# A change to a kernel

A Trainium2 kernel in raw Bass. Each change is traced through the code before it is run; then its result is given, and at the end why.

## The inputs

From the reference program:

~~~python
D_MODEL = 1024
BATCH = 1
SEQ = 1024
DEPTH = 2
N_A = max(1, DEPTH // 2)
N_B = DEPTH - N_A
D_RNN = 1280
RNN_BLOCKS = 10
RNN_BW = D_RNN // RNN_BLOCKS
CONV_WIDTH = 4
LRU_C = 8.0
N_HEADS = 8
QK_NOPE = 128
QK_ROPE = 64
V_DIM = 128
KV_RANK = 256
Q_RANK = 384
ROPE_THETA = 10000.0
Q_BLOCK = 128
ATTN_SCALE = (QK_NOPE + QK_ROPE) ** -0.5
EPS = 1e-6
DA_HEADS = 8
DA_HEAD_DIM = 64
DA_WIDTH = DA_HEADS * 2 * DA_HEAD_DIM
SSD_WIDTH = D_MODEL
SSD_HEAD_DIM = 64
SSD_HEADS = SSD_WIDTH // SSD_HEAD_DIM
SSD_GROUPS = 2
SSD_STATE = 128
SSD_CONV = 4
SSD_CHUNK = 128
SSD_CONV_DIM = SSD_WIDTH + 2 * SSD_GROUPS * SSD_STATE
SW_HEADS = 16
SW_KV_HEADS = 2
SW_GQ = SW_HEADS // SW_KV_HEADS
SW_HEAD_DIM = 64
SW_WIDTH = SW_HEADS * SW_HEAD_DIM
SW_KV_WIDTH = SW_KV_HEADS * SW_HEAD_DIM
WINDOW = 128
EPS_2 = 1e-5
N_EVEN = (DEPTH + 1) // 2
N_ODD = DEPTH // 2
EVEN_IN = 4 * DA_WIDTH + SSD_WIDTH + SSD_CONV_DIM + SSD_HEADS
ODD_IN = 2 * SW_WIDTH + 2 * SW_KV_WIDTH
def setup_inputs(seed=0):
    out = dict(first_inputs(seed))
    for name, value in second_inputs(seed + 1).items():
        if name != "x":
            out[name + "_2"] = value
    return out
def setup_inputs(seed=0):
    import zlib
    import numpy as np
    out = dict(_drawn_inputs(seed))
    spreads = {}
    factors = {'norm_a': 4.263,
     'b_rg': 8.0,
     'b_ig': 8.0,
     'norm_kv': 8.0,
     'kv_norm': 8.0,
     'norm_b': 8.0,
     'q_norm': 8.0,
     'norm_a_2': 2.871,
     'conv_b_a_2': 3.682,
     'ssd_norm_a_2': 4.879,
     'lambda_q1_a_2': 4.699,
     'lambda_k1_a_2': 8.0,
     'subln_a_2': 8.0,
     'norm_c_2': 8.0,
     'b_in_c_2': 5.678,
     'final_norm_2': 22.661,
     'd_skip_a_2': 7.371,
     'sinks_c_2': 36.39}
    for name, (base, spread) in spreads.items():
        noise = np.random.default_rng([zlib.crc32(name.encode()), seed]).standard_normal(out[name].shape)
        drawn = base * np.exp(spread * noise) if base else spread * noise
        out[name] = __import__('jax').numpy.asarray(drawn.astype(out[name].dtype))
    for name, factor in factors.items():
        out[name] = (out[name] * factor).astype(out[name].dtype)
    return out
~~~

## The kernel

This version passes the check below. Parts that the changes do not touch are left out, as marked.

~~~python
from contextlib import ExitStack
import numpy as np
import concourse.bass as bass
from concourse import mybir
from concourse.alu_op_type import AluOpType as ALU
F32 = mybir.dt.float32
F32R = mybir.dt.float32r
ACT = mybir.ActivationFunctionType
AX = mybir.AxisListType
P = 128
S = 1024
HALF = 512
D = 1024
DT = D // P
QT = S // P
QG = 2 * P
RNN_TILES = 10
MLA_HEADS, Q_KT, KV_KT = 8, 3, 2
# ... lines 19 to 22 left out
SSD_HEADS, HD = 16, 64
CONV_TILES, Z_TILES = 12, 8
SW_PAIRS = 8
# ... lines 26 to 46 left out
class Core:
# ... lines 48 to 51 left out
    def sem(self, name):
        return self.ctx.enter_context(self.nc.semaphore(name))
    def sems(self, prefix, names):
        s = {n: self.nc.alloc_semaphore(name=f"{prefix}_{n}") for n in names.split()}
        self.stage_sems += s.values()
        return s
# ... lines 58 to 63 left out
        self.sp = self.pe = self.act = self.dve = self.pool = None
    def sync(self, program):
        self.sp = program
# ... lines 67 to 98 left out
    def __init__(self, eng, sem, per=0, b=0):
        self.eng, self.sem, self.base, self.n = eng, sem, per * b, 0
# ... lines 101 to 106 left out
def as_f32(ap):
    return ap.bitcast(F32)
class Tile:
    def __init__(self, j0, h, per, i):
        self.slot = (j0 + h) % 2
        self.before = (j0 + h) // 2 + (per // 2) * i
        self.first = isinstance(self.before, int) and self.before == 0
def load_ahead(sp, k, j0, h, per, i, further=0, shift=None):
# ... lines 115 to 119 left out
def split_hi(act, k, t, width=DT * P):
    act.wait_ge(k.w_loaded[t.slot], t.before * 16 + 16)
    if not t.first:
        act.wait_ge(k.tile_done[t.slot], t.before)
    act.activation(k.w_hi_sb[:, t.slot, 0:width], k.w_raw[:, t.slot, 0:width],
                   ACT.Copy).then_inc(k.w_hi[t.slot], 1)
def split_lo(dve, k, t, width=DT * P):
    dve.wait_ge(k.w_hi[t.slot], t.before + 1)
    dve.tensor_tensor(k.w_lo_sb[:, t.slot, 0:width], k.w_raw[:, t.slot, 0:width],
                      as_f32(k.w_hi_sb[:, t.slot, 0:width]), ALU.subtract).then_inc(k.w_lo[t.slot], 1)
# ... lines 130 to 137 left out
def multiply_part(pe, k, t, acc, kt, kts, wk0=0, x0=0):
    w = slice((wk0 + kt) * P, (wk0 + kt + 1) * P)
    for n in range(2):
        mm = three_passes(pe, bank(acc, n), k.w_hi_sb[:, t.slot, w], k.w_lo_sb[:, t.slot, w],
                          bank(k.xh[:, x0 + kt, :], n), bank(k.xl[:, x0 + kt, :], n), kt == 0, kt == kts - 1)
    return mm
def multiply(pe, k, t, acc, kts, wk0=0, x0=0, operand=None):
    for kt in range(kts):
        if operand is not None:
            pe.wait_ge(operand[0], operand[1] + kt + 1)
        mm = multiply_part(pe, k, t, acc, kt, kts, wk0, x0)
    return mm
STATS = "ss v sd chain diag rb"
def stats_pe_sum(pe, k, s, b, ss, inv, squares_sum=None):
    sq = k.stat_sq if squares_sum is None else squares_sum
# ... lines 153 to 155 left out
        mm = pe.matmul(ss[:, t:t + 1], sq[:, t * P:(t + 1) * P], k.inv_col[:, inv:inv + 1],
                       start=True, stop=True)
# ... lines 158 to 161 left out
        mm = pe.matmul(bank(rb, n), k.ones[:, :], bank(k.stat_diag, n), start=True, stop=True)
# ... lines 163 to 167 left out
    v, sd, r, u = (k.stat[:, n, :] for n in range(4))
    dve.wait_ge(s["ss"], b + 1)
    dve.tensor_scalar(v, ss[:, 0:QT], eps, None, ALU.add).then_inc(s["v"], 1)
    link = Link(dve, s["chain"], 5, b)
# ... lines 172 to 185 left out
    sq = e.enter_context(nc.sbuf_tensor("begin_sq", [P, 2, S], F32))
# ... lines 187 to 206 left out
        for kt in range(DT):
# ... lines 208 to 270 left out
        self.k, self.y0, self.raw, self.totals = k, y0, raw, totals
        self.j0, self.split = k.tile, 0
        self.s = k.sems(prefix, " ".join(f"in{n}" for n in range(len(raw))) + " hi lo")
    def tile(self, q):
        return Tile(self.j0, q, 2, 0)
# ... lines 276 to 304 left out
def project_halves(k, c, prefix, y0, kts, after, out=None, gain=None, begun=None, own=None):
    nc = k.nc
    j0, extra = k.tile, kts - DT
# ... lines 308 to 318 left out
    def sb(name, shape, dt=F32):
        return c.enter_context(nc.sbuf_tensor(prefix + "_" + name, shape, dt))
    own = own or {}
    if "raw" in own:
        raw = own["raw"]
    else:
        whole = sb("raw", [P, 8, HALF])
        raw = [whole[:, n, :] for n in range(8)]
    n_raw = len(raw)
    sq = own["sq"] if "sq" in own else sb("sq", [P, 4, HALF])
# ... lines 329 to 333 left out
    if double:
        sum2 = own["sum2"] if "sum2" in own else sb("sum2", [P, S])
        sq2 = own["sq2"] if "sq2" in own else sb("sq2", [P, 4, HALF])
        gg, st = sb("gg", [P, DT]), sb("st", [P, 6, QT])
# ... lines 338 to 362 left out
    def tile(q):
        return Tile(j0, q, 2, 0)
# ... lines 365 to 374 left out
    def sums(h, n=0):
        at = HALF + 16 * h + HS * n
        return k.acc[:, 1, at:at + HS]
# ... lines 378 to 401 left out
    def operand_high(act, q):
        h, d = divmod(q, kts)
        y, sem, value = source(q)
        act.wait_ge(sem, value)
        if gain is None:
            act.activation(high[d][:, half(h)], y, ACT.Copy).then_inc(s["hi"], 1)
        else:
            act.activation(high[d][:, half(h)], y, ACT.Identity,
                           scale=k.vec[:, VEC[gain] + d:VEC[gain] + d + 1]).then_inc(s["hi"], 1)
    def operand_low(dve, q):
        h, d = divmod(q, kts)
        y = source(q)[0]
        dve.wait_ge(s["hi"], q - q0 + 1)
        if gain is None:
            dve.tensor_tensor(low[d][:, half(h)], y, as_f32(high[d][:, half(h)]), ALU.subtract).then_inc(s["lo"], 1)
        else:
            dve.scalar_tensor_tensor(out=low[d][:, half(h)], in0=y, scalar=k.vec[:, VEC[gain] + d:VEC[gain] + d + 1],
                                     in1=as_f32(high[d][:, half(h)]), op0=ALU.mult, op1=ALU.subtract
                                     ).then_inc(s["lo"], 1)
# ... lines 421 to 425 left out
    def _(sp):
        def load_y(q):
            h, d = divmod(q, kts)
            n = q - q0
            if n >= n_raw:
                sp.wait_ge(s["lo"], n - n_raw + 1)
            sp.dma_start(raw[n % n_raw], k.y_dram[y0 + d][:, half(h)]).then_inc(s[f"in{n % n_raw}"], 16)
# ... lines 433 to 626 left out
    def _(dve):
# ... lines 628 to 631 left out
        def statistics(h):
            at = slice(HS * h, HS * h + HS)
            dve.wait_ge(s["ss"], h + 1)
            if not double:
                v, sd, r, u = (k.stat[:, n, at] for n in range(4))
# ... lines 637 to 739 left out
        link(dve.scalar_tensor_tensor(out=p, in0=p, scalar=c, in1=w, op0=ALU.add, op1=ALU.mult))
    link(dve.scalar_tensor_tensor(out=p, in0=p, scalar=1.0, in1=u, op0=ALU.add, op1=ALU.mult))
    link(dve.tensor_scalar(p, p, 2.0, None, ALU.mult))
    link(dve.scalar_tensor_tensor(out=out, in0=x, scalar=0.0, in1=p, op0=ALU.max, op1=ALU.add))
class Ahead:
    count = 6
    def __init__(self, k, c):
        def sb(name, shape, dt=F32):
            return c.enter_context(k.nc.sbuf_tensor("out_a_" + name, shape, dt))
        self.raw = sb("raw", [P, RNN_TILES - 1, HALF])
# ... lines 750 to 752 left out
def rglru(k, d, const, rows, ahead, factor):
    nc = k.nc
    j0 = k.tile
# ... lines 756 to 759 left out
    def sb(name, cols=S, dt=F32):
        return d.enter_context(nc.sbuf_tensor("rnn_" + name, [P, cols], dt))
# ... lines 762 to 847 left out
    def _(act):
        def front(b):
            x = x_tile(b)
            act.wait_ge(k.acc_free[x.slot], x.before + 1)
            if b >= 2:
                act.wait_ge(s["bi"], b - 1)
            act.activation(conv_x(b), u[:, 3:S + 3], ACT.Identity, scale=col("conv_w", 30 + b),
                           bias=col("conv_b", b)).then_inc(s["conv"], 1)
# ... lines 856 to 898 left out
    def _(dve):
# ... lines 900 to 927 left out
        def front(b):
            x = x_tile(b)
            dve.wait_ge(k.tile_done[x.slot], x.before + 1)
            dve.tensor_tensor(u[:, 3:S + 3], k.acc[:, x.slot, :], factor[:, :], ALU.mult
                              ).then_inc(k.acc_free[x.slot], 1)
            dve.wait_ge(s["conv"], b + 1)
            link = Link(dve, s["taps"], 3, b)
            for tap in (2, 1, 0):
                link(dve.scalar_tensor_tensor(out=conv_x(b), in0=u[:, tap:tap + S], scalar=col("conv_w", 10 * tap + b),
                                              in1=conv_x(b), op0=ALU.mult, op1=ALU.add))
# ... lines 938 to 1013 left out
def mla_inputs(k, c, ka, kb, rope, tables):
    nc = k.nc
    j0 = k.tile
    gate0 = KV_KT + 1 + Q_KT
    count = gate0 + MLA_HEADS
# ... lines 1019 to 1021 left out
    def sb(name, shape):
        return c.enter_context(nc.sbuf_tensor("mlai_" + name, shape, F32))
    ckv, cq = sb("ckv", [P, KV_KT, S]), sb("cq", [P, Q_KT, S])
    sq, sum_q = sb("sq", [P, 2, S]), sb("sum_q", [P, S])
    t12 = c.enter_context(nc.sbuf_tensor("mlai_t12", [64, 2, S], F32))
# ... lines 1027 to 1031 left out
    def tile(h):
        return Tile(j0, h, 2, 0)
# ... lines 1034 to 1050 left out
    def _(pe):
# ... lines 1052 to 1076 left out
        front = 3
# ... lines 1078 to 1193 left out
def mla_heads(k, c, ka, kb, rope, ready, kept):
    nc = k.nc
    store_last, kept = kept
    j0, row0 = k.tile, k.shift + k.tile
# ... lines 1198 to 1201 left out
    def sb(name, shape, dt=F32):
        return c.enter_context(nc.sbuf_tensor("mlah_" + name, shape, dt))
# ... lines 1204 to 1218 left out
    first = {"v": k.aux[:, 0, :], "r": k.aux[:, 1, :], "q": k.acc[:, 0, :], "k": k.acc[:, 1, :]}
# ... lines 1220 to 1223 left out
    def index(name, b):
        return tiles.index((name, b)) if b < MLA_HEADS else len(tiles) + MLA_ORDER.index(name)
    def tile(name, b):
        return Tile(j0, index(name, b), 2, 0)
# ... lines 1228 to 1274 left out
        def units(name, b, between=None):
# ... lines 1276 to 1300 left out
        def scores(b, t, between=None):
# ... lines 1302 to 1399 left out
    def _(act):
# ... lines 1401 to 1443 left out
        for b in range(MLA_HEADS):
            more = b < last
            for t in range(QT):
# ... lines 1447 to 1463 left out
                if not more and t == 7:
                    act.wait_ge(k.tile_done[begun.tile(0).slot], begun.tile(0).before + 1)
                    split_hi(act, k, begun.tile(2))
# ... lines 1467 to 1488 left out
    def _(dve):
        def maximum(b, t):
            N = QT * b + t
            st = k.att[:, :, t % 2, 0:1]
# ... lines 1493 to 1496 left out
        def norm(b, t):
            N = QT * b + t
            st = k.att[:, :, t % 2, 0:1]
# ... lines 1500 to 1520 left out
        def rotate(b, part):
            t, at = tile("r", b - b % 2), 64 * (b % 2)
            turned, raw = t12[:, 0, :], t12[:, 1, :]
# ... lines 1524 to 1597 left out
        split_lo(dve, k, begun.tile(2))
# ... lines 1599 to 1609 left out
def differential_attention(k, d, tables):
    nc = k.nc
    per = 4
    j0, shift = k.tile, k.shift
    k.tile += per * DA_HEADS
    s = k.sems("da", "tab_k tab_q kbr qbr qbh kac kbl half freed vtr vals tanh y_out stored sq v sd chain scaled turned "
                     "s_full top shifted exp rec p pt pth pv y")
    def sb(name, shape, dt=F32):
        return d.enter_context(nc.sbuf_tensor("da_" + name, shape, dt))
    o = sb("o", [P, 2, S])
    qa, qb, ka, kb = (sb(n, [P, 2, S], F32R) for n in ("qa", "qb", "ka", "kb"))
    vt, v, both, g = (sb(n, [P, S]) for n in ("vt", "v", "both", "g"))
# ... lines 1622 to 1643 left out
        load_ahead(sp, k, j0, 2, per, 0, shift=shift)
# ... lines 1645 to 1899 left out
    def _(dve):
# ... lines 1901 to 1923 left out
        def maximum(b, t):
            for m in range(2):
                st = k.att[:, :, t % 2, m:m + 1]
# ... lines 1927 to 1931 left out
        def softmax(b, t):
            nk = att_keys(t)
            st = k.att[:, :, t % 2, :]
# ... lines 1935 to 1948 left out
        def statistics(b):
            v_, sd, r, u = (k.stat[:, n, :] for n in range(4))
# ... lines 1951 to 1970 left out
        first = k.vec[64:128, VEC["slope8"]:VEC["slope8"] + 1]
# ... lines 1972 to 2007 left out
def heads_and_ssd(k, tables):
    with ExitStack() as c:
# ... lines 2010 to 2013 left out
        steps = step_sizes_and_z(k, m)
        chunks = ssd_chunks(k, m)
        e0, e1 = (m.e[:, n, :, :].rearrange("p (n h) l -> p n (h l)", n=4) for n in range(2))
        own = {"raw": [e[:, n, :] for e in (e0, e1) for n in range(4)], "sq": m.work[:, 6 * S:8 * S].rearrange("p (n c) -> p n c", n=4),
               "tmp": m.work[:, 0:2 * S].rearrange("p (n c) -> p n c", n=4), "free": ((m.s["sq"], 2 * QT),),
               "first": (m.s["first"], DT), "load": m, "sequential": True}
        together(k, heads, conv, steps, chunks, project_halves(k, c, "out_ssd", DT, DT, "c2", gain="ssd_norm", own=own))
class Chunks:
    def __init__(self, k, c):
# ... lines 2023 to 2029 stand in the diff
        self.xbc, self.e = sb("xbc", [P, 2, CONV_TILES, P]), sb("e", [P, 2, SSD_HEADS, P])
        self.zc, self.dg = sb("zc", [P, Z_TILES, P]), sb("dg", [P, DT, P])
# ... lines 2032 to 2041 stand in the diff
        sp.dma_start(self.xbc[:, b % 2, :, :], self.k.g_dram.rearrange("t p s -> p t s")[:, :, self.tokens(b)]
                     ).then_inc(self.s[f"in_x{b % 2}"], 16)
    def load_z(self, sp, b):
        sp.dma_start(self.zc[:, :, :], self.k.z_dram.rearrange("t p s -> p t s")[:, :, self.tokens(b)]
                     ).then_inc(self.s["in_z"], 16)
    def load_c(self, sp, b):
# ... lines 2048 to 2057 stand in the diff
        dve.tensor_tensor(e, e, self.tab[:, b, 1, :].unsqueeze(2).to_broadcast([P, SSD_HEADS, P]),
                          ALU.subtract).then_inc(self.s["e1"], 1)
    def decays(self, act, b):
        ef = self.e[:, b % 2, :, :].rearrange("p h l -> p (h l)")
        act.wait_ge(self.s["e1"], b + 1)
        act.activation(ef, ef, ACT.Relu, scale=-1.0).then_inc(self.s["e2"], 1)
        act.wait_ge(self.s["e2"], b + 1)
        act.activation(ef, ef, ACT.Exp, scale=-1.0).then_inc(self.s["e"], 1)
def conv_tiles(k, m):
    nc = k.nc
    j0, iters = k.tile, CONV_TILES // 2
# ... lines 2069 to 2081 left out
        def tile(i, h):
            if not isinstance(i, int):
                load_ahead(sp, k, j0, h, 2, i, shift=m.shift)
            sp.wait_ge(s["y"], 2 * i + h + 1)
            sp.dma_start(k.g_dram[bass.ds(2 * i + h, 1)].rearrange("a p c -> (a p) c"), y[:, :]
                         ).then_inc(s["stored"], 16)
# ... lines 2088 to 2098 left out
        def tile(i, h):
            t, b = Tile(j0, h, 2, i), 2 * i + h
            act.wait_ge(k.tile_done[t.slot], t.before + 1)
            if not isinstance(i, int) or h:
                act.wait_ge(s["y"], b)
            act.activation(u[:, 3:S + 3], k.acc[:, t.slot, :], ACT.Copy)
            act.activation(xc[:, :], k.acc[:, t.slot, :], ACT.Identity,
                           scale=k.vec[:, bass.ds(VEC["conv_w2"] + 36 + b, 1)],
                           bias=k.vec[:, bass.ds(VEC["conv_b2"] + b, 1)]).then_inc(k.acc_free[t.slot], 1)
            if not isinstance(i, int) or h:
                split_hi(act, k, Tile(j0, h + 2, 2, i))
            act.wait_ge(s["taps"], 3 * b + 3)
            act.activation(tg[:, :], xc[:, :], ACT.Tanh).then_inc(s["tanh"], 1)
# ... lines 2112 to 2117 left out
        def tile(i, h):
            t, b = Tile(j0, h, 2, i), 2 * i + h
            dve.wait_ge(k.acc_free[t.slot], t.before + 1)
            link = Link(dve, s["taps"], 3, b)
            for tap in (2, 1, 0):
                link(dve.scalar_tensor_tensor(out=xc[:, :], in0=u[:, tap:tap + S],
                                              scalar=k.vec[:, bass.ds(VEC["conv_w2"] + 12 * tap + b, 1)],
                                              in1=xc[:, :], op0=ALU.mult, op1=ALU.add))
            if not isinstance(i, int) or h:
                split_lo(dve, k, Tile(j0, h + 2, 2, i))
            dve.wait_ge(s["tanh"], b + 1)
            if not isinstance(i, int) or h:
                dve.wait_ge(s["stored"], 16 * b)
            dve.scalar_tensor_tensor(out=y[:, :], in0=tg[:, :], scalar=1.0, in1=xc[:, :],
                                     op0=ALU.add, op1=ALU.mult).then_inc(s["y"], 1)
        dve.memset(u[:, 0:3], 0.0).then_inc(s["edge"], 1)
        dve.wait_ge(s["edge"], 1)
        tiles(dve, tile)
# ... lines 2136 to 2145 stand in the diff
    block = Stage()
    x, neg, mag, e, u, v, p, da, cs, cst = (wk[:, n, :] for n in range(10))
    a = k.small16[:, :]
    t_dt = Tile(j0, 0, 2, 0)
    def by_chunk(ap):
# ... lines 2151 to 2168 stand in the diff
            t = z_tile(i, h)
            load_ahead(sp, k, j0, 1 + h, 2, i, shift=m.shift)
            sp.wait_ge(k.acc_free[t.slot], t.before + 1)
            sp.dma_start(k.z_dram[bass.ds(2 * i + h, 1)].rearrange("a p c -> (a p) c"), z[:, h, :]
                         ).then_inc(s[f"stored{h}"], 16)
        def store_cs():
            sp.wait_ge(s["cst"], 1)
# ... lines 2176 to 2187 stand in the diff
    def _(pe):
# ... lines 2189 to 2195 stand in the diff
                mm = pe.transpose(k.aux[:, 0, q * P:(q + 1) * P], raw[:, q * P:(q + 1) * P], k.ident[:, :])
            mm.then_inc(s["turned"], 1)
        def sums():
            pe.wait_ge(s["da"], 1)
            pe.matmul(k.aux[:, 1, 0:w], k.triu[:, :], da, start=True, stop=True)
            pe.matmul(k.aux[:, 1, HALF:HALF + w], k.ones[:, :], da, start=True, stop=True).then_inc(s["cs"], 1)
        def turn_sums():
            pe.wait_ge(s["csc"], 1)
# ... lines 2204 to 2217 stand in the diff
            act.wait_ge(s["mag"], 1)
            act.activation(e, mag, ACT.Exp, scale=-1.0).then_inc(s["e"], 1)
        def exp_sums():
            act.wait_ge(s["diff"], 1)
# ... lines 2222 to 2232 stand in the diff
            link(dve.tensor_copy(by_chunk(x), k.aux[:, 0, :].rearrange("p (c h) -> p c h", h=P)[:, :, 0:SSD_HEADS]))
            softplus_front(link, dve, x, neg, mag).then_inc(s["mag"], 1)
            dve.wait_ge(s["e"], 1)
            softplus_back(link, dve, x, e, u, v, p, neg)
            link(dve.tensor_copy(tab[:, :, 0, :], by_chunk(neg)))
            dve.wait_ge(s["ea"], 1)
# ... lines 2239 to 2241 left out
        def sums():
            dve.wait_ge(s["cs"], 1)
            dve.tensor_copy(cs, k.aux[:, 1, 0:w]).then_inc(s["neg"], 1)
            dve.wait_ge(s["neg"], 1)
            dve.tensor_copy(tab[:, :, 1, :], by_chunk(cs)).then_inc(s["csc"], 1)
            dve.tensor_copy(tab[:, :, 4, :], by_chunk(k.aux[:, 1, HALF:HALF + w])).then_inc(s["neg"], 1)
            dve.wait_ge(s["neg"], 2)
            dve.wait_ge(s["csc"], 1)
            dve.tensor_tensor(tab[:, :, 3, :], tab[:, :, 4, :], tab[:, :, 1, :], ALU.subtract).then_inc(s["diff"], 1)
        def copy_sums():
            dve.wait_ge(s["turned"], 2)
            dve.tensor_copy(cst, k.aux[:, 0, 0:w]).then_inc(s["cst"], 1)
        dve.memset(raw[:, :], 0.0).then_inc(s["zero"], 1)
        dve.wait_ge(k.tile_done[t_dt.slot], t_dt.before + 1)
        dve.wait_ge(s["zero"], 1)
# ... lines 2257 to 2263 stand in the diff
    k.tile += DT
    s, tab, xbc, e, zc, dg, btok, cbm, st = m.s, m.tab, m.xbc, m.e, m.zc, m.dg, m.btok, m.cbm, m.st
    last = QT - 1
    xs, xdt, xdd, h, hd, yt = (m.work[:, n * S:(n + 1) * S] for n in range(6))
    yy = m.work[:, 6 * S:8 * S].rearrange("p (n c) -> p n c", n=2)
    tz, zs = k.stat_sq, k.stat_diag
    block = Stage()
    z6, z7 = Tile(j0, -2, 2, 0), Tile(j0, -1, 2, 0)
    px, pz, pb = k.acc[:, z6.slot, :], k.acc[:, z7.slot, :], k.aux[:, 0, :]
# ... lines 2273 to 2279 left out
    def tile(j):
        return Tile(j0, j, 2, 0)
    @block.sync
    def _(sp):
        def store(b):
            sp.wait_ge(s["yt"], b + 1)
# ... lines 2286 to 2302 stand in the diff
                m.load_c(sp, b + 2)
            if b == last:
                sp.wait_ge(s["yd"], last)
                sp.wait_ge(s["stored"], 16 * (QT // 2))
# ... lines 2307 to 2312 left out
        for q in range(4, 8):
            m.load_half(sp, q)
        store(last)
        sp.wait_ge(s["stored"], 16 * QT)
# ... lines 2317 to 2338 stand in the diff
                mm = pe.transpose(pz[:, t * P:(t + 1) * P], yy[:, b % 2, t * P:(t + 1) * P], k.ident[:, :])
            mm.then_inc(s["turned"], 1)
        def carried(b, g):
            x = xbc[:, b % 2, :, :]
# ... lines 2343 to 2349 left out
        def project(j, n, kts):
            t = tile(j)
            if kts[0] == 0:
                if n:
                    pe.wait_ge(s["added"], j + 1)
                else:
                    wait_tile(pe, k, t)
                    if j:
                        pe.wait_ge(k.acc_free[tile(j - 1).slot], tile(j - 1).before + 1)
            for kt in kts:
                if not j and not n:
                    pe.wait_ge(s["ylo"], kt + 1)
                w = slice(kt * P, (kt + 1) * P)
                mm = three_passes(pe, pu, k.w_hi_sb[:, t.slot, w], k.w_lo_sb[:, t.slot, w],
                                  bank(k.xh[:, kt, :], n), bank(k.xl[:, kt, :], n), kt == 0, kt == DT - 1)
            if kts[-1] == DT - 1:
                mm.then_inc(k.tile_done[t.slot] if n else s["first"], 1)
        early, late = range(DT // 2), range(DT // 2, DT)
        def turn_gate(b):
            pe.wait_ge(s["in_z"], 16 * b + 16)
            if b >= 2:
                pe.wait_ge(s["yt"], b - 1)
            if not b:
                pe.wait_ge(k.acc_free[z7.slot], z7.before + 1)
            for t in range(8):
                mm = pe.transpose(pz[:, t * P:(t + 1) * P], zc[:, t, :], k.ident[:, :])
            mm.then_inc(s["tz"], 1)
        def states(b):
            pe.wait_ge(s["btok"], b + 1)
            pe.wait_ge(s["cbm"], b + 1)
            pe.wait_ge(s["xdd"], b + 1)
            for g in range(2):
                mm = pe.matmul(bank(pb, g), btok[:, g * P:(g + 1) * P], bank(xdd, g), start=True, stop=True)
            mm.then_inc(s["st"], 1)
        def diagonal(b):
            x = xbc[:, b % 2, :, :]
            pe.wait_ge(s["xs"], b + 1)
            pe.wait_ge(s["xdt"], b + 1)
            pe.wait_ge(s["g"], b + 1)
            pe.wait_ge(s["dg"], 1)
            for t in range(DT):
                pe.matmul(px[:, t * P:(t + 1) * P], x[:, t, :], dg[:, t, :], start=True, stop=False)
                for n in (2 * t, 2 * t + 1):
# ... lines 2393 to 2407 stand in the diff
            carried(b, 0)
            project(b, 0, early)
            carried(b, 1)
            if b < last:
                states(b)
# ... lines 2413 to 2416 left out
            project(b, 1, early)
            if b < last:
                front(b + 1)
            project(b, 1, late)
        pe.wait_ge(s["yt"], last)
        turn_output(last)
# ... lines 2423 to 2440 stand in the diff
            if b:
                act.wait_ge(s["stored"], 16 * b)
            act.activation(yt, pz, ACT.Copy).then_inc(s["yt"], 1)
        def squares(b):
            act.wait_ge(s["yy"], b + 1)
            for g in range(2):
                act.activation(tz[:, g * HALF:(g + 1) * HALF], yy[:, b % 2, g * HALF:(g + 1) * HALF], ACT.Square,
                               accum_out=st[:, b % 2, 0, g:g + 1]).then_inc(s["sq"], 1)
        def root(b):
            act.wait_ge(s["v"], b + 1)
            act.activation(st[:, b % 2, 2, :], st[:, b % 2, 1, :], ACT.Sqrt).then_inc(s["sd"], 1)
        def gate(b):
            act.wait_ge(s["tz"], b + 1)
# ... lines 2454 to 2472 stand in the diff
            if b < last:
                m.decays(act, b + 1)
            squares(b)
# ... lines 2476 to 2481 left out
    def _(pool):
        d = k.row[:, ROW["d_skip"]:ROW["d_skip"] + SSD_HEADS].rearrange("p (t e) -> p t e", e=2)
        pool.tensor_tensor(dg[:, :, :].rearrange("p t (e l) -> p t e l", l=HD),
                           k.ident[:, :].rearrange("p (e l) -> p e l", l=HD).unsqueeze(1).to_broadcast([P, DT, 2, HD]),
                           d.unsqueeze(3).to_broadcast([P, DT, 2, HD]), ALU.mult).then_inc(s["dg"], 1)
        for b in range(QT):
# ... lines 2488 to 2493 stand in the diff
                if b:
                    pool.wait_ge(s["st"], b)
                pool.tensor_tensor(heads(xdd), heads(xdt), head_col(b, 3), ALU.mult
                                   ).then_inc(s["xdd"], 1)
            if 0 < b < last:
                pool.wait_ge(s["h"], b)
                if b == 1:
                    pool.wait_ge(s["ylo"], DT)
# ... lines 2502 to 2516 stand in the diff
            if n:
                dve.wait_ge(k.tile_done[t.slot], t.before + 1)
            else:
                dve.wait_ge(s["first"], j + 1)
            dve.tensor_tensor(r, pu, r, ALU.add).then_inc(k.acc_free[t.slot] if n else s["added"], 1)
# ... lines 2522 to 2527 left out
        def variance(b):
            dve.wait_ge(s["sq"], 2 * b + 2)
            dve.tensor_scalar(st[:, b % 2, 1, :], st[:, b % 2, 0, :], 1.0 / HALF, EPS2, ALU.mult, ALU.add
                              ).then_inc(s["v"], 1)
        def norm(b):
            v, sd, r, u = (st[:, b % 2, n, :] for n in range(1, 5))
            dve.wait_ge(s["sd"], b + 1)
            newton(Link(dve, s["rms"], 5, b), dve, v, sd, r, u)
# ... lines 2536 to 2548 stand in the diff
                dve.wait_ge(s["yy"], b)
            dve.scalar_tensor_tensor(out=zs[:, :], in0=tz[:, :], scalar=1.0, in1=pz,
                                     op0=ALU.add, op1=ALU.mult).then_inc(s["zs"], 1)
        def state(b):
            dve.wait_ge(s["st"], b + 1)
# ... lines 2554 to 2557 left out
            else:
                dve.tensor_copy(h, pb).then_inc(s["h"], 1)
        def summed(b):
            y = yy[:, b % 2, :]
            dve.wait_ge(s["yd"], b + 1)
            if b:
# ... lines 2564 to 2570 stand in the diff
            dve.wait_ge(s["y2"], b + 1)
# ... lines 2572 to 2598 stand in the diff
            if b < last:
                state(b)
                m.differences(dve, b + 1)
            split_lo(dve, k, tile(b + 1))
            summed(b)
            times_gate(b)
# ... lines 2605 to 2611 stand in the diff
def window_attention(k, c, d, const):
    nc = k.nc
    per, iters = 4, SW_PAIRS // 2
    j0, shift = k.tile, k.shift
    k.tile += 2 + 2 * SW_PAIRS
    s = k.sems("sw", "table dist kah kac kal kbc vtr vhi vals qah qal dgh dgl graw tanh gate s_full top m shifted "
                     "sinkd exp sum rec p pt pth ptl pv y stored")
    def sb(name, shape, dt=F32R):
        return c.enter_context(nc.sbuf_tensor("sw_" + name, shape, dt))
# ... lines 2621 to 2626 left out
    st = sb("st", [P, 2, 8, 2], F32)
    y, tg, vt = k.stat_sq, k.stat_diag, g
    raw = sb("raw", [P, 4, HALF], F32)
    ka, kb, qa = (d.enter_context(nc.sbuf_tensor("sw_" + name, shape, F32R)) for name, shape in
                  (("ka", [P, 2, S]), ("kb", [P, 2, S]), ("qa", [P, 2, 2, S])))
    acc = k.acc[:, j0 % 2, :]
# ... lines 2633 to 2637 left out
    turned, out_v = k.aux[:, 1, 0:HALF], k.aux[:, 1, HALF:HALF + QG]
# ... lines 2639 to 2692 left out
    def _(pe):
# ... lines 2694 to 2708 left out
        def pair(i, par, last):
            p = 2 * i + par
            nxt = (q_tile(i, par + 1), g_tile(i, par + 1))
            for n in range(QT):
# ... lines 2713 to 2735 left out
                first = max(n - 1, 0)
# ... lines 2737 to 2774 left out
    def _(act):
# ... lines 2776 to 2792 left out
        def pair(i, par, last):
            p = 2 * i + par
            for n in range(QT):
# ... lines 2796 to 2803 left out
                if last:
                    if n == 0:
                        act.wait_ge(k.tile_done[g_tile(i, par).slot], g_tile(i, par).before + 1)
                        split_hi(act, k, begun.tile(1))
# ... lines 2808 to 2812 left out
                    if n == 7:
                        act.wait_ge(k.tile_done[begun.tile(0).slot], begun.tile(0).before + 1)
                        split_hi(act, k, begun.tile(2))
# ... lines 2816 to 2859 left out
    def _(dve):
# ... lines 2861 to 2880 left out
        def pair(i, par, last):
            p = 2 * i + par
            for n in range(QT):
# ... lines 2884 to 2905 left out
                if last:
                    if n == 0:
                        split_lo(dve, k, begun.tile(1))
# ... lines 2909 to 2912 left out
                    if n == 7:
                        split_lo(dve, k, begun.tile(2))
# ... lines 2915 to 2922 left out
def build(nc, stream, x_t, const, tables, vec, rows, out, y_dram, g_dram, z_dram, cs_dram, stop=99):
    with ExitStack() as ctx:
        k = Core(nc, ctx)
        k.stream, k.y_dram, k.g_dram, k.z_dram, k.cs_dram = stream, y_dram, g_dram, z_dram, cs_dram
        def sb(name, shape, dt=F32):
            return ctx.enter_context(nc.sbuf_tensor(name, shape, dt))
        k.resid = sb("resid", [P, DT, S])
        k.xh = sb("operand_hi", [P, DT, S], F32R)
        k.xl = sb("operand_lo", [P, DT, S], F32R)
# ... lines 2932 to 2936 left out
        k.ident = sb("ident", [P, P])
        k.ident_r = sb("ident_r", [P, P], F32R)
        k.ones = sb("ones", [P, P])
        k.triu = sb("triu", [P, P])
# ... lines 2941 to 2950 left out
        k.acc = ctx.enter_context(nc.psum_tensor("acc", [P, 2, S], F32))
        k.aux = ctx.enter_context(nc.psum_tensor("aux", [P, 2, S], F32))
# ... lines 2953 to 2961 left out
            elif name == "tile_done":
# ... lines 2963 to 2965 left out
        with ExitStack() as c:
            ahead = Ahead(k, c)
            with ExitStack() as d:
                factor = d.enter_context(nc.sbuf_tensor("begin_factor", [P, S], F32))
                with ExitStack() as e:
                    first = begin(k, e, x_t, const, vec, factor, ahead)
# ... lines 2972 to 3056 left out
def constants():
    p, j = np.arange(P)[:, None], np.arange(QG)[None]
    ident = np.eye(P)
# ... lines 3060 to 3087 left out
~~~

## The check

Each version is built for the chip and then run in the instruction-level simulator with its race detector on. The run must end, and the outputs must be finite and agree with the reference within bounds. A version can fail by a data race, a semaphore race, a deadlock, NaN or inf, wrong values, a read of memory that it has not written, or a refusal by the build. The simulator fills memory that was never written with NaN and refuses most reads of bytes that still belong to an earlier tile.

## Change 1, to the kernel above

~~~diff
--- before.py
+++ after.py
@@ -2023,7 +2023,8 @@
         nc = k.nc
         self.k, self.shift = k, k.shift
         self.s = k.sems("ssd", "in_x0 in_x1 in_z in_c0 in_c1 tx tz tb cb xs btok tanh zs cbm xdt xdd e1 e2 e g hd h yo st yd y1 y2 "
-                               "yy dg sq v sd rms yn turned yt stored in_y0 in_y1 in_y2 in_y3 in_y4 yhi ylo first added")
+                               "yy dg sq v sd rms yn turned yt stored in_y0 in_y1 in_y2 in_y3 in_y4 in_y5 in_y6 in_y7 "
+                               "yhi ylo first added")
         def sb(name, shape):
             return c.enter_context(nc.sbuf_tensor("ssd_" + name, shape, F32))
         self.tab = sb("tab", [P, QT, 5, SSD_HEADS])
@@ -2032,10 +2033,9 @@
         self.work = sb("work", [P, 8 * S])
         self.btok, self.cbm, self.st = sb("btok", [P, QG]), sb("cbm", [P, 2, P]), sb("st", [P, 2, 5, 2])
         e1 = self.e[:, 1, :, :].rearrange("p h l -> p (h l)")
-        hd, yt, yy1 = (self.work[:, n * S:(n + 1) * S] for n in (4, 5, 7))
         self.e1 = e1
-        self.raw = (hd, yt, e1[:, 0:S], e1[:, S:2 * S], yy1)
-        self.buffer_of = (0, 1, 2, 3, 4, 0, 1, 4)
+        self.raw = [self.work[:, n * S:(n + 1) * S] for n in range(6)] + [e1[:, 0:S], e1[:, S:2 * S]]
+        self.pb = k.aux[:, 0, :]
     def tokens(self, b):
         return slice(b * P, (b + 1) * P)
     def load_x(self, sp, b):
@@ -2048,10 +2048,56 @@
         sp.dma_start(self.e[:, b % 2, :, :].rearrange("p h l -> p (h l)"),
                      self.k.cs_dram[b:b + 1].to_broadcast([P, SSD_HEADS * P])).then_inc(self.s[f"in_c{b % 2}"], 16)
     def load_y(self, sp, d):
-        n = self.buffer_of[d]
-        if n in self.buffer_of[:d]:
-            sp.wait_ge(self.s["ylo"], self.buffer_of.index(n) + 1)
-        sp.dma_start(self.raw[n], self.k.y_dram[d]).then_inc(self.s[f"in_y{n}"], 16)
+        sp.dma_start(self.raw[d], self.k.y_dram[d]).then_inc(self.s[f"in_y{d}"], 16)
+    def operand_high(self, act, d):
+        act.wait_ge(self.s[f"in_y{d}"], 16)
+        act.activation(self.k.xh[:, d, :], self.raw[d], ACT.Copy).then_inc(self.s["yhi"], 1)
+    def operand_low(self, dve, d):
+        dve.wait_ge(self.s["yhi"], d + 1)
+        dve.tensor_tensor(self.k.xl[:, d, :], self.raw[d], as_f32(self.k.xh[:, d, :]), ALU.subtract
+                          ).then_inc(self.s["ylo"], 1)
+    def turn_x(self, pe, b):
+        x = self.xbc[:, b % 2, :, :]
+        pe.wait_ge(self.s[f"in_x{b % 2}"], 16 * (b // 2) + 16)
+        if b:
+            pe.wait_ge(self.s["y2"], b)
+        for t in range(8):
+            mm = pe.transpose(self.px[:, t * P:(t + 1) * P], x[:, t, :], self.k.ident[:, :])
+        mm.then_inc(self.s["tx"], 1)
+    def turn_b(self, pe, b):
+        x = self.xbc[:, b % 2, :, :]
+        pe.wait_ge(self.s[f"in_x{b % 2}"], 16 * (b // 2) + 16)
+        if b:
+            pe.wait_ge(self.s["h"], b)
+        for g in range(2):
+            mm = pe.transpose(self.pb[:, g * P:(g + 1) * P], x[:, 8 + g, :], self.k.ident[:, :])
+        mm.then_inc(self.s["tb"], 1)
+        for g in range(2):
+            mm = pe.matmul(self.pb[:, HALF + g * P:HALF + (g + 1) * P], x[:, 8 + g, :], x[:, 10 + g, :],
+                           start=True, stop=True)
+        mm.then_inc(self.s["cb"], 1)
+    def x_by_token(self, act, b):
+        act.wait_ge(self.s["tx"], b + 1)
+        act.wait_ge(self.s["xdt"], b) if b else act.wait_ge(self.s["ylo"], 1)
+        act.activation(self.work[:, 0:S], self.px, ACT.Copy).then_inc(self.s["xs"], 1)
+    def b_by_token(self, act, b):
+        act.wait_ge(self.s["tb"], b + 1)
+        if b:
+            act.wait_ge(self.s["st"], b)
+        act.activation(self.btok[:, :], self.pb[:, 0:QG], ACT.Copy).then_inc(self.s["btok"], 1)
+    def causal(self, dve, b):
+        dve.wait_ge(self.s["cb"], b + 1)
+        if b:
+            dve.wait_ge(self.s["g"], b)
+        dve.tensor_tensor(self.cbm[:, :, :], self.pb[:, HALF:HALF + QG].rearrange("p (g l) -> p g l", l=P),
+                          self.k.triu[:, :].unsqueeze(1).to_broadcast([P, 2, P]), ALU.mult).then_inc(self.s["cbm"], 1)
+    def masked(self, dve, b):
+        by_group = self.e[:, b % 2, :, :].rearrange("p (g h) l -> p g h l", g=2)
+        dve.wait_ge(self.s["e"], b + 1)
+        dve.wait_ge(self.s["cbm"], b + 1)
+        dve.tensor_tensor(by_group, by_group,
+                          self.cbm[:, :, :].unsqueeze(2).to_broadcast([P, 2, SSD_HEADS // 2, P]),
+                          ALU.mult).then_inc(self.s["g"], 1)
     def differences(self, dve, b):
         dve.wait_ge(self.s[f"in_c{b % 2}"], 16 * (b // 2) + 16)
         e = self.e[:, b % 2, :, :]
@@ -2136,10 +2182,11 @@
     return block
 def step_sizes_and_z(k, m):
     nc = k.nc
-    j0, iters, peeled, tab = k.tile, Z_TILES // 2, 2, m.tab
+    j0, iters, tab = k.tile, Z_TILES // 2, m.tab
     k.tile += 1 + Z_TILES
     w = QT * SSD_HEADS
-    s = k.sems("dt", "zero turned link mag e ea neg da cs diff exps csc cst stored stored0 stored1")
+    s = k.sems("dt", "zero turned link mag e ea neg da cs diff exps csc cst stored stored0 stored1 "
+                     "read")
     z = m.work[:, 6 * S:8 * S].rearrange("p (n c) -> p n c", n=2)
     raw = m.e1[:, 0:S]
     wk = m.work[:, 4 * S + 4:4 * S + 4 + 10 * w].rearrange("p (n c) -> p n c", n=10)
@@ -2151,18 +2198,13 @@
         return ap.rearrange("p (c h) -> p c h", h=SSD_HEADS)
     def z_tile(i, h):
         return Tile(j0, 1 + h, 2, i)
-    def rounds(eng, tile, between):
-        for n in range(2 * peeled):
+    z6, z7 = z_tile(iters - 1, 0), z_tile(iters - 1, 1)
+    m.px, m.z_stored = k.acc[:, z6.slot, :], (s["stored0"], 16 * iters)
+    def rounds(tile, between):
+        for n in range(Z_TILES):
             tile(n // 2, n % 2)
             if n in between:
                 between[n]()
-        with eng.Fori(peeled, iters - 1) as i:
-            for h in range(2):
-                tile(i, h)
-        for h in range(2):
-            tile(iters - 1, h)
-            if h == 0 and "end" in between:
-                between["end"]()
     @block.sync
     def _(sp):
         def tile(i, h):
@@ -2176,12 +2218,12 @@
             sp.dma_start(k.cs_dram.rearrange("c (h l) -> (c h) l", l=P), cst).then_inc(s["stored"], 16)
             sp.wait_ge(s["stored"], 16)
             m.load_c(sp, 0)
-            for d in range(4):
+            for d in range(DT):
                 m.load_y(sp, d)
         load_ahead(sp, k, j0, 0, 2, 0, shift=m.shift)
         m.load_x(sp, 0)
         m.load_x(sp, 1)
-        rounds(sp, tile, {3: store_cs})
+        rounds(tile, {3: store_cs})
         for h in range(2):
             sp.wait_ge(s[f"stored{h}"], 16 * iters)
     @block.tensor
@@ -2189,7 +2231,15 @@
         def tile(i, h):
             t = z_tile(i, h)
             wait_tile(pe, k, t)
-            multiply(pe, k, t, k.acc[:, t.slot, :], DT).then_inc(k.tile_done[t.slot], 1)
+            for kt in range(DT):
+                mm = multiply_part(pe, k, t, k.acc[:, t.slot, :], kt, DT)
+                if 2 * i + h == Z_TILES - 1:
+                    if kt < DT - 1:
+                        mm.then_inc(s["read"], 1)
+                    if kt == 4:
+                        pe.wait_ge(k.acc_free[z6.slot], z6.before + 1)
+                        m.turn_x(pe, 0)
+            mm.then_inc(k.tile_done[t.slot], 1)
         def turn_steps():
             pe.wait_ge(k.acc_free[t_dt.slot], t_dt.before + 1)
             for q in range(QT):
@@ -2204,14 +2254,23 @@
             pe.transpose(k.aux[:, 0, 0:w], cs, k.ident[:, :]).then_inc(s["turned"], 1)
         wait_tile(pe, k, t_dt)
         multiply(pe, k, t_dt, k.acc[:, t_dt.slot, :], DT).then_inc(k.tile_done[t_dt.slot], 1)
-        rounds(pe, tile, {0: turn_steps, 2: sums, 3: turn_sums})
-        pe.wait_ge(s["cst"], 1)
+        def first_chunk():
+            pe.wait_ge(s["cst"], 1)
+            m.turn_b(pe, 0)
+        rounds(tile, {0: turn_steps, 2: sums, 3: turn_sums, 4: first_chunk})
     @block.scalar
     def _(act):
         def tile(i, h):
             t = z_tile(i, h)
             split_hi(act, k, Tile(j0, 2 + h, 2, i))
+            if 2 * i + h == Z_TILES - 1:
+                for d in range(DT - 1):
+                    act.wait_ge(s["read"], d + 1)
+                    m.operand_high(act, d)
+                m.x_by_token(act, 0)
             act.wait_ge(k.tile_done[t.slot], t.before + 1)
+            if 2 * i + h == Z_TILES - 1:
+                m.operand_high(act, DT - 1)
             act.wait_ge(s[f"stored{h}"], 16 * i)
             act.activation(z[:, h, :], k.acc[:, t.slot, :], ACT.Copy).then_inc(k.acc_free[t.slot], 1)
         def exp_steps():
@@ -2222,11 +2281,14 @@
             act.activation(tab[:, :, 2, :], tab[:, :, 1, :], ACT.Exp).then_inc(s["exps"], 1)
             act.activation(tab[:, :, 3:5, :], tab[:, :, 3:5, :], ACT.Exp).then_inc(s["exps"], 1)
         act.activation(a, k.row[:, ROW["a_log"]:ROW["a_log"] + SSD_HEADS], ACT.Exp).then_inc(s["ea"], 1)
-        rounds(act, tile, {0: exp_steps, 3: exp_sums, "end": lambda: m.decays(act, 0)})
+        rounds(tile, {0: exp_steps, 3: exp_sums, 4: lambda: m.decays(act, 0), 5: lambda: m.b_by_token(act, 0)})
     @block.vector
     def _(dve):
         def tile(i, h):
             split_lo(dve, k, Tile(j0, 2 + h, 2, i))
+            if 2 * i + h == Z_TILES - 1:
+                for d in range(DT):
+                    m.operand_low(dve, d)
         def steps():
             dve.wait_ge(s["turned"], 1)
             link = Link(dve, s["link"])
@@ -2257,7 +2319,8 @@
         dve.tensor_scalar(raw[0:SSD_HEADS, :], k.acc[0:SSD_HEADS, t_dt.slot, :],
                           k.vec[0:SSD_HEADS, VEC["dt_bias"]:VEC["dt_bias"] + 1], None,
                           ALU.add).then_inc(k.acc_free[t_dt.slot], 1)
-        rounds(dve, tile, {0: steps, 3: lambda: (sums(), copy_sums()), "end": lambda: m.differences(dve, 0)})
+        rounds(tile, {0: steps, 3: lambda: (sums(), copy_sums()), 4: lambda: m.differences(dve, 0),
+                      5: lambda: (m.causal(dve, 0), m.masked(dve, 0))})
     return block
 def ssd_chunks(k, m):
     j0 = k.tile
@@ -2286,17 +2349,13 @@
             sp.dma_start(k.y_dram[DT:2 * DT].rearrange("t p s -> p t s")[:, :, m.tokens(b)],
                          yt.rearrange("p (t l) -> p t l", l=P)).then_inc(s["stored"], 16)
         m.load_z(sp, 0)
-        for d in (4, 5, 6):
-            m.load_y(sp, d)
-        sp.wait_ge(s["ylo"], 4)
+        sp.wait_ge(s["ylo"], DT)
         m.load_c(sp, 1)
         load_ahead(sp, k, j0, 0, 2, 0, shift=m.shift)
         for b in range(QT):
             if b < last:
                 sp.wait_ge(s["tz"], b + 1)
                 m.load_z(sp, b + 1)
-            if not b:
-                m.load_y(sp, 7)
             if b + 2 < QT:
                 sp.wait_ge(s["yd"], b + 1)
                 m.load_x(sp, b + 2)
@@ -2317,22 +2376,8 @@
     @block.tensor
     def _(pe):
         def front(b):
-            x = xbc[:, b % 2, :, :]
-            pe.wait_ge(s[f"in_x{b % 2}"], 16 * (b // 2) + 16)
-            if b:
-                pe.wait_ge(s["y2"], b)
-            for t in range(8):
-                mm = pe.transpose(px[:, t * P:(t + 1) * P], x[:, t, :], k.ident[:, :])
-            mm.then_inc(s["tx"], 1)
-            if b:
-                pe.wait_ge(s["h"], b)
-            for g in range(2):
-                mm = pe.transpose(pb[:, g * P:(g + 1) * P], x[:, 8 + g, :], k.ident[:, :])
-            mm.then_inc(s["tb"], 1)
-            for g in range(2):
-                mm = pe.matmul(pb[:, HALF + g * P:HALF + (g + 1) * P], x[:, 8 + g, :], x[:, 10 + g, :],
-                               start=True, stop=True)
-            mm.then_inc(s["cb"], 1)
+            m.turn_x(pe, b)
+            m.turn_b(pe, b)
         def turn_output(b):
             pe.wait_ge(s["yn"], 2 * b + 2)
             for t in range(8):
@@ -2393,15 +2438,13 @@
                     d = slice(n * HD, (n + 1) * HD)
                     mm = pe.matmul(px[:, d], e[:, b % 2, n, :], xdt[:, d], start=False, stop=n % 2 == 1)
             mm.then_inc(s["yd"], 1)
-        pe.wait_ge(k.acc_free[z6.slot], z6.before + 1)
-        front(0)
         diagonal(0)
+        project(0, 0, early)
+        project(0, 0, late)
+        states(0)
         turn_gate(0)
-        states(0)
-        project(0, 0, early)
+        project(0, 1, early)
         front(1)
-        project(0, 0, late)
-        project(0, 1, early)
         project(0, 1, late)
         for b in range(1, QT):
             turn_gate(b)
@@ -2423,18 +2466,8 @@
     @block.scalar
     def _(act):
         def by_token(b):
-            act.wait_ge(s["tx"], b + 1)
-            if b:
-                act.wait_ge(s["xdt"], b)
-            act.activation(xs, px, ACT.Copy).then_inc(s["xs"], 1)
-            act.wait_ge(s["tb"], b + 1)
-            if b:
-                act.wait_ge(s["st"], b)
-            act.activation(btok[:, :], pb[:, 0:QG], ACT.Copy).then_inc(s["btok"], 1)
-        def operand(d):
-            n = m.buffer_of[d]
-            act.wait_ge(s[f"in_y{n}"], 16 * m.buffer_of[:d + 1].count(n))
-            act.activation(k.xh[:, d, :], m.raw[n], ACT.Copy).then_inc(s["yhi"], 1)
+            m.x_by_token(act, b)
+            m.b_by_token(act, b)
         def output(b):
             act.wait_ge(s["turned"], b + 1)
             act.wait_ge(s["ylo"], DT)
@@ -2454,19 +2487,12 @@
             if b:
                 act.wait_ge(s["zs"], b)
             act.activation(tz[:, :], pz, ACT.Tanh, scale=0.5).then_inc(s["tanh"], 1)
-        by_token(0)
-        for d in range(4):
-            operand(d)
+        split_hi(act, k, tile(1))
+        m.decays(act, 1)
         gate(0)
-        operand(4)
-        operand(5)
-        m.decays(act, 1)
-        operand(6)
-        operand(7)
         by_token(1)
         squares(0)
         root(0)
-        split_hi(act, k, tile(1))
         for b in range(1, QT):
             gate(b)
             split_hi(act, k, tile(b + 1))
@@ -2488,6 +2514,8 @@
             pool.wait_ge(s["xs"], b + 1)
             if b:
                 pool.wait_ge(s["yd"], b)
+            else:
+                pool.wait_ge(s["ylo"], 3)
             pool.tensor_tensor(heads(xdt), heads(xs), head_col(b, 0), ALU.mult).then_inc(s["xdt"], 1)
             pool.wait_ge(s["xdt"], b + 1)
             if b < last:
@@ -2502,15 +2530,6 @@
                 pool.tensor_tensor(heads(hd), heads(h), head_col(b, 4), ALU.mult).then_inc(s["hd"], 1)
     @block.vector
     def _(dve):
-        def causal(b):
-            dve.wait_ge(s["cb"], b + 1)
-            if b:
-                dve.wait_ge(s["g"], b)
-            dve.tensor_tensor(cbm[:, :, :], pb[:, HALF:HALF + QG].rearrange("p (g l) -> p g l", l=P),
-                              k.triu[:, :].unsqueeze(1).to_broadcast([P, 2, P]), ALU.mult).then_inc(s["cbm"], 1)
-        def operand(d):
-            dve.wait_ge(s["yhi"], d + 1)
-            dve.tensor_tensor(k.xl[:, d, :], m.raw[m.buffer_of[d]], as_f32(k.xh[:, d, :]), ALU.subtract).then_inc(s["ylo"], 1)
         def added(j, n):
             t = tile(j)
             r = bank(k.resid[:, j, :], n)
@@ -2536,13 +2555,6 @@
             for g in range(2):
                 y_g = bank(yy[:, b % 2, :], g)
                 dve.tensor_scalar(y_g, y_g, r[:, g:g + 1], None, ALU.mult).then_inc(s["yn"], 1)
-        def masked(b):
-            by_group = e[:, b % 2, :, :].rearrange("p (g h) l -> p g h l", g=2)
-            dve.wait_ge(s["e"], b + 1)
-            dve.wait_ge(s["cbm"], b + 1)
-            dve.tensor_tensor(by_group, by_group,
-                              cbm[:, :, :].unsqueeze(2).to_broadcast([P, 2, SSD_HEADS // 2, P]),
-                              ALU.mult).then_inc(s["g"], 1)
         def gated(b):
             dve.wait_ge(s["tanh"], b + 1)
             if b:
@@ -2564,7 +2576,7 @@
                 dve.wait_ge(s["y1"], 2 * b)
                 dve.tensor_tensor(y, px, y, ALU.add).then_inc(s["y2"], 1)
             else:
-                dve.wait_ge(s["in_z"], 16)
+                dve.wait_ge(*m.z_stored)
                 dve.tensor_copy(y, px).then_inc(s["y2"], 1)
         def times_gate(b):
             y = yy[:, b % 2, :]
@@ -2572,27 +2584,19 @@
             dve.wait_ge(s["zs"], b + 1)
             dve.scalar_tensor_tensor(out=y, in0=y, scalar=0.5, in1=zs[:, :],
                                      op0=ALU.mult, op1=ALU.mult).then_inc(s["yy"], 1)
-        causal(0)
-        masked(0)
-        for d in range(4):
-            operand(d)
+        split_lo(dve, k, tile(1))
         summed(0)
+        m.differences(dve, 1)
+        added(0, 0)
         state(0)
-        m.differences(dve, 1)
-        operand(4)
-        operand(5)
         gated(0)
         times_gate(0)
-        operand(6)
-        operand(7)
-        causal(1)
+        m.causal(dve, 1)
         variance(0)
-        added(0, 0)
-        split_lo(dve, k, tile(1))
         for b in range(1, QT):
             added(b - 1, 1)
             carried(b, 0)
-            masked(b)
+            m.masked(dve, b)
             gated(b)
             carried(b, 1)
             norm(b - 1)
@@ -2605,7 +2609,7 @@
             added(b, 0)
             variance(b)
             if b < last:
-                causal(b + 1)
+                m.causal(dve, b + 1)
         norm(last)
         added(last, 1)
     return block
~~~

### Trace

1. Hunks in order.
- Semaphores: `in_y5 in_y6 in_y7` added to "ssd".
- `Chunks.raw`: now `work` blocks 0..5 plus the two halves of `e1`; `buffer_of` gone; `pb` = `k.aux[:, 0, :]`.
- `load_y` loses its wait. `operand_high/low`, `turn_x`, `turn_b`, `x_by_token`, `b_by_token`, `causal`, `masked` become methods.
- `step_sizes_and_z`: Fori unrolled; semaphore `read` added; `m.px`, `m.z_stored` set; all eight `load_y` at round 3.
- PE: last z tile increments `read` and runs `turn_x(0)` after kt 4; `turn_b(0)` at round 4.
- ACT: `operand_high` 0..6 and `x_by_token(0)` before the last tile_done, 7 after; `decays(0)`, `b_by_token(0)` at rounds 4 and 5.
- DVE: `operand_low` 0..7 in the last tile; differences, causal, masked at rounds 4 and 5.
- `ssd_chunks`: SP waits `ylo` 8 before `load_c(1)`; PE, ACT and DVE prologues reordered; Pool waits `ylo` 3; `summed(0)` waits `*m.z_stored`.

2. Semaphore names. Each `in_y{d}` gets one +16 and one wait for 16, so no two DMAs share a count. `read` gets seven increments (kt 0..6), waited as 1..7. Four more semaphores than before. The printed name lists for "ssd", "da" and "dt" come to about 100 against 256 on the core; the other lists are partly left out.

3. Do the early loads overwrite live bytes in `work`? `wk` starts at 4S+4 and has 10*128 = 1280 columns, ending at 5S+260, so it lies in raw[4] and raw[5]. `store_cs` issues loads after `sp.wait_ge(s["stored"], 16)`, the store of `cst`. `cst` is copied after `turned` 2, which is PE's read of `cs`; that transpose follows `csc`, which DVE signals after reading `cs`. `da` was read by the sums matmuls, before `cs` 1; `x, neg, mag, e` were consumed before that. Nothing later in rounds 3..7 names `wk`: `exp_sums` works on `tab`. Closed.

4. raw[0..3] are columns 0..4S, not loaded this early before. The start 4S+4 suggests the convolution's `xc, tg, y, u` occupy 0..4S+3; their declarations are left out. SP's steps program issues `m.load_x(sp, 0)` ahead of its rounds, and this reads every g_dram tile, so the twelve conv stores must have completed on SP already. The twelfth store needs `y` 12, which follows the last tanh and taps; all reads of `u, xc, tg` precede it. The exact SP wait is left out.

5. raw[6], raw[7] are e1. The dt `raw` in `e1[:, 0:S]` is read by PE before `turned` 1, which precedes the cst chain. `load_c(0)` writes e[:, 0], a different half. `load_c(1)` writes e1 only after `sp.wait_ge(s["ylo"], DT)`, when both operand reads are done. Closed.
The DRAM side: y_dram[4..7] is now read earlier. The old text read tiles 0..3 here and 4..6 after waits on z stores, `acc_free` and `ylo`, and no printed wait belonging to the heads' stores lies between the two spots. The heads' SP wait itself is left out.

6. xh/xl overwritten under the last z tile. `multiply_part` at kt covers both n and all passes, then `mm.then_inc(s["read"], 1)`. The Trainium skill page on TensorE says matmuls start and complete in program order, so `read` d+1 means slices 0..d are no longer needed. ACT waits `read` d+1 before writing xh[d]; DVE waits `yhi` d+1 before xl[d]. Slice 7 waits for tile_done. At kt 4 `mm` already has its one increment and `turn_x` does not rebind it. Closed.

7. PSUM for `turn_x(0)` inside the open group. Steps j0 becomes chunk j0+9: z6 is index 7 from base, z7 index 8, hence opposite slots. `px` is z6's two banks, the open accumulation is in z7's. The PSUM page limits the first-matmul clearing to the bank written, so the z7 sums survive. PE waits `acc_free[z6.slot]`, ACT's copy of z6 in tile(3,0), before ACT's tile(3,1). No cycle: ACT's operand 6 needs `read` 7, for which PE, with the group open, needs only that copy and `in_x0`.

8. `turn_b(0)` at round 4 writes aux banks 0 and 1 after `cst` 1, the DVE's last read of aux 0. `sums` used aux[:, 1], whose copies precede cst on DVE with `neg` 2. `b_by_token(0)` reads bank 0 after `tb`, while the cb matmuls write bank 1. `causal(0)` reads bank 1 after `cb` 1. `states(0)` rewrites both after `btok` 1 and `cbm` 1. Closed.

9. Deadlock at rounds 3..5. DVE round 4 `differences(0)` waits `in_c0`; SP issues it at round 3 after acc_free of z tile 3 (ACT tile 3, already past) and cst (DVE round 3). ACT `decays(0)` waits `e1` 1 from DVE round 4. DVE round 5 waits `cb` from PE round 4 and `e` from ACT round 4. Every edge points backward.

10. Reuse of raw blocks. xs (block 0): `x_by_token(0)` waits `ylo` 1. xdt, xdd (1, 2): Pool waits `ylo` 3 before xdt and xdd follows. h (3): `state(0)` waits `st` 1; PE reaches `states(0)` after `project(0, 0, late)`, which waited `ylo` 8. hd (4): Pool waits `ylo` DT at b=1. yt (5): `output` waits `ylo` DT. Blocks 6, 7: `summed(0)` writes block 6 after stored0 >= 64, all four z stores of half 0. Block 7 at b=1 follows `load_z(0)`, issued after both stored waits, through tz, tanh and `gated(0)`. All closed.

11. Last z tile crossings. ACT: split_hi(index 9), operands 0..6, `x_by_token(0)` needing tx 1 and ylo 1. DVE: split_lo(9), then operand_low(0) needing yhi 1. ylo 1 needs nothing later on ACT. Operand 7 needs tile_done, which PE gives without waiting on either.

12. Chunk prologue. PE: diagonal(0) needs xs, xdt, g, dg, all available. project(0,0) needs ylo 8 and gives `first` 1. states(0), turn_gate(0) need xdd, in_z, acc_free z7. project(0,1) needs `added` 1: DVE runs split_lo(tile 1), summed(0), differences(1), added(0,0). split_lo needs ACT's first item; differences(1) needs `in_c1`, behind ylo 8. ACT `decays(1)` needs e1 2, then gate(0) needs tz 1. front(1) needs y2 1 and h 1; state(0) follows added(0,0) and needs st 1, already issued. by_token(1) needs tx 2, xdt 1, st 1. causal(1) needs cb 2; variance(0) needs sq 2, whose squares need yy 1, before it on DVE. No cycle.
The loop then begins with added(0,1), after project(0,1,late); `pu` was released by `added` 1.

13. Weight slots: split_hi(tile(1)) waits tile_done of index 8, the z7 tile. The load for index 10 or 11 is issued before the SP loop, so it does not depend on tz. The body of `load_ahead` is left out. Unrolled trips pass plain integers, a form peeled trips already used.

14. Weighing. No fault found. The riskiest new accesses are the xh overwrite under the last z tile, closed by `act.wait_ge(s["read"], d + 1)`, and the loads into blocks 0..3, closed by the conv store order that `load_x` requires. What remains open sits in left-out waits of the conv and heads stages. The forecast is a pass.

Verdict before the run: it passes the check (chance of passing: 85 in 100).

### Result

The version failed with a data race.

~~~text
PsumBankConflict: PSUM bank conflict (core 0): PE WRITE(acc) and the earlier DVE READ(acc) both use PSUM bank 0, partitions 0-31, and nothing orders them: the earlier instruction is DVE instruction #1799 and engine PE is only synchronized with DVE instructions through #1798.
Prior Instruction I-18157 : DVE TensorScalarPtr wait:S[ssd_tanh]>=1 out=[dt.float32@stat_diag_set:[[1024, 128], [1, 1024]]] in=[dt.float32@stat_sq_set:[[1024, 128], [1, 1024]], 1, dt.float32@acc_set:[[2048, 128], [1, 1024]]] op0=AluOpType.add reverse0=False op1=AluOpType.mult reverse1=False apply_transpose=False is_tensor_scalar_addr=False is_scalar_tensor_tensor=True is_tensor_tensor_scan=False negate_second_output=False  update:S[ssd_zs]++1
Current Instruction I-13113 :  PE Matmult wait:S[ssd_in_z]>=32 out=[dt.float32@acc_set:[[2048, 128], [1, 128]]] in=[dt.float32@ident_set:[[128, 128], [1, 128]], dt.float32@ssd_zc_set:[[1024, 128], [1, 128]]] start_tensor_calc=True stop_tensor_calc=True is_transpose=True tile_size=(128, 128) tile_position=(0, 0) 
~~~

## Trying a fix

The DVE read waits for `ssd_tanh` 1, so it is `gated(0)` reading `pz`. The PE write waits for `ssd_in_z` 32, so it is `turn_gate(1)` transposing into `pz`. For b = 1 `turn_gate` waits only for `in_z`; the `yt` wait starts at b = 2. Before the change DVE ran `gated(0)` ahead of `added(0, 0)`, so the wait for `added` 1 in `project(0, 1, early)` covered it. The change moved `added(0, 0)` ahead of `state(0)` and `gated(0)`. The last DVE point PE knows is now `h` 1 from `state(0)`, likely #1798; `gated(0)` is #1799. PE needs a wait for `zs` 1, which `gated(0)` raises. In `turn_gate` it guards exactly this write and keeps the new DVE order. From b = 2, `norm` follows `gated` on DVE and reaches PE through `yn`.

~~~diff
--- before.py
+++ after.py
@@ -2415,4 +2415,6 @@
             if b >= 2:
                 pe.wait_ge(s["yt"], b - 1)
+            elif b:
+                pe.wait_ge(s["zs"], b)
             if not b:
                 pe.wait_ge(k.acc_free[z7.slot], z7.before + 1)
~~~

`zs` 1 follows the DVE read and, through `tanh` 1, the ACT read of `pz`. No cycle arises: `gated(0)` needs `first` 1, `st` 1 and `tz` 1, all issued by PE before `turn_gate(1)`. The second `zs` increment needs `tz` 2, after this wait. The remaining risk is another order that `added` 1 used to carry, in the left-out part of `carried` or a later chunk; the printed waits for `y2`, `h`, `cbm` and `acc_free` look sufficient. Chance of passing: 85 in 100.

The patched version passed the check.

The run confirms that the missing order was the fault: with PE waiting for `zs` 1 the check passes, though the patched version was not run on a chip. The patch cures it, and the change stays whole. It gives up an overlap that was unsafe, chunk 1's gate transposes beside the read of `pz`. That `yn` covers b = 2 and later rests on printed lines: `turn_gate(b)` waits for `yt` b - 1, which `output(b - 2)` raises after `turn_output(b - 2)`, and that waits for the `yn` of `norm(b - 2)`, which follows `gated(b - 1)` on DVE.

## Why change 1 failed

Before PE rewrites a PSUM bank and quadrant, its waits protect them only if their signals follow the last reader on every other engine. `in_z` shows that chunk 0's transposes are done, since SP loads again after `tz` 1, but not that anyone has read them.

The PSUM page states that a TensorE write and a VectorE read overlapping in one bank and quadrant raise `PSUM_COLLISION`, and such reads mostly return wrong data. A chip is exposed whenever the two overlap.

The trace in hindsight. Step 12 went wrong. It follows PE's waits as far as `front(1)`, checks them for a cycle, and ends with "`pu` was released by `added` 1". It looked for deadlock and never asked who still reads `pz` when the loop opens with `turn_gate(1)`. It used the new place of `added(0,0)` without noting that the old place, after `times_gate(0)`, had carried an order.

The printed `turn_gate` and the DVE hunk together give the race before any run.

Step 14's "No fault found" falls with it: it weighed the `xh` overwrite, which a printed wait closes, and the loads into blocks 0..3, whose SP wait is left out, but not the rewrite of `pz`. These counts stand on recounting: 1280 columns in step 3, indices 7 and 8 in step 7, all four z stores of half 0 giving 64 in step 10, index 9 in step 11.

To carry over. When a signalling instruction is moved earlier on an in-order queue, list every access that used to precede it and now follows it, and check that each later access on another engine or by a DMA that conflicts with one of these, in PSUM or in SBUF, is still ordered after it. A check for cycles does not cover this.
